# A change to a kernel

A Trainium2 kernel in raw Bass. Each change is traced through the code before it is run; then its result is given, and at the end why.

## The inputs

From the reference program:

~~~python
D_MODEL = 1024
BATCH = 1
SEQ = 256
DEPTH = 2
CHUNK = 128
A_GROUPS = 4
A_GROUP_DIM = 128
A_WIDTH = A_GROUPS * A_GROUP_DIM
B_HEADS = 4
B_HEAD_DIM = 128
B_WIDTH = B_HEADS * B_HEAD_DIM
B_ROT = B_HEAD_DIM // 4
IDX_HEADS = 4
IDX_DIM = 64
IDX_ROT = IDX_DIM // 4
TOPK_MAX = 256
Q_BLOCK = 128
C_WIDTH = 512
CONV_WIDTH = 3
N_BRANCH = 3
D_IN = 2 * A_WIDTH + 3 * B_WIDTH + IDX_HEADS * IDX_DIM + IDX_DIM + IDX_HEADS + 3 * C_WIDTH + N_BRANCH * D_MODEL
N_GROUPS = 4
EXP_PER_GROUP = 8
N_EXPERTS = N_GROUPS * EXP_PER_GROUP
TOP_K_EXP = 2
D_FF_EXPERT = 512
MOE_BLOCK = 128
ROPE_THETA = 500000.0
EPS = 1e-6
NEG = -1e30
kernel_name = "hybrid_gmlp_dsa_shortconv_hiermoe"
_drawn_inputs = setup_inputs
def setup_inputs(seed: int = 0) -> dict:
    key = jax.random.key(seed)
    ks = jax.random.split(key, 20)
    f32 = jnp.float32
    nrm = lambda k, shape, scale: jax.random.normal(k, shape, f32) * scale
    return {
        "x": nrm(ks[0], (BATCH, SEQ, D_MODEL), 1.0),
        "positions": jnp.broadcast_to(jnp.arange(SEQ, dtype=jnp.int32), (BATCH, SEQ)),
        "norm_mix_g": 1.0 + nrm(ks[1], (DEPTH, D_MODEL), 0.02),
        "norm_ffn_g": 1.0 + nrm(ks[2], (DEPTH, D_MODEL), 0.02),
        "norm_final_g": 1.0 + nrm(ks[3], (D_MODEL,), 0.02),
        "w_in": nrm(ks[4], (DEPTH, D_MODEL, D_IN), D_MODEL ** -0.5),
        "gmlp_ws": nrm(ks[5], (DEPTH, A_GROUPS, CHUNK, CHUNK), CHUNK ** -0.5),
        "gmlp_b": 1.0 + nrm(ks[6], (DEPTH, A_GROUPS, CHUNK), 0.02),
        "conv_w": nrm(ks[7], (DEPTH, CONV_WIDTH, C_WIDTH), CONV_WIDTH ** -0.5),
        "w_proj_a": nrm(ks[8], (DEPTH, A_WIDTH, D_MODEL), A_WIDTH ** -0.5),
        "w_proj_b": nrm(ks[9], (DEPTH, B_WIDTH, D_MODEL), B_WIDTH ** -0.5),
        "w_proj_c": nrm(ks[10], (DEPTH, C_WIDTH, D_MODEL), C_WIDTH ** -0.5),
        "w_out": nrm(ks[11], (DEPTH, D_MODEL, D_MODEL), D_MODEL ** -0.5),
        "router_group_w": nrm(ks[12], (DEPTH, D_MODEL, N_GROUPS), D_MODEL ** -0.5),
        "router_group_b": nrm(ks[13], (DEPTH, N_GROUPS), 0.01),
        "router_expert_w": nrm(ks[14], (DEPTH, D_MODEL, N_EXPERTS), D_MODEL ** -0.5),
        "router_expert_b": nrm(ks[15], (DEPTH, N_EXPERTS), 0.01),
        "expert_w_gate": nrm(ks[16], (DEPTH, N_EXPERTS, D_MODEL, D_FF_EXPERT), D_MODEL ** -0.5),
        "expert_w_up": nrm(ks[17], (DEPTH, N_EXPERTS, D_MODEL, D_FF_EXPERT), D_MODEL ** -0.5),
        "expert_w_down": nrm(ks[18], (DEPTH, N_EXPERTS, D_FF_EXPERT, D_MODEL), D_FF_EXPERT ** -0.5),
    }
def setup_inputs(seed=0):
    import zlib
    import numpy as np
    out = dict(_drawn_inputs(seed))
    spreads = {}
    factors = {'norm_final_g': 3.0, 'gmlp_b': 3.575, 'router_group_b': 6.879, 'router_expert_b': 5.078}
    for name, (base, spread) in spreads.items():
        noise = np.random.default_rng([zlib.crc32(name.encode()), seed]).standard_normal(out[name].shape)
        drawn = base * np.exp(spread * noise) if base else spread * noise
        out[name] = __import__('jax').numpy.asarray(drawn.astype(out[name].dtype))
    for name, factor in factors.items():
        out[name] = (out[name] * factor).astype(out[name].dtype)
    return out
~~~

## The kernel

This version passes the check below. Parts that the changes do not touch are left out, as marked.

~~~python
from contextlib import ExitStack
import numpy as np
import concourse.bass as bass
from concourse import mybir
P = 128
ALU = mybir.AluOpType
ACT = mybir.ActivationFunctionType
AX = mybir.AxisListType
F32 = mybir.dt.float32
F32R = mybir.dt.float32r
I32 = mybir.dt.int32
U32 = mybir.dt.uint32
# ... lines 13 to 21 left out
def build_trunk(nc, x_in, positions, norm_mix_g, norm_ffn_g, norm_final_g, w_in, gmlp_ws, gmlp_b, conv_w,
                w_proj_a, w_proj_b, w_proj_c, w_out, router_group_w, router_group_b,
                router_expert_w, router_expert_b, expert_w_gate, expert_w_up, expert_w_down, out):
    _, S, D = x_in.shape
    DEPTH, _, D_IN = w_in.shape
    NT = S // P
    KC = D // P
    HEADS, HD = 4, P
# ... lines 30 to 36 left out
    NE = router_expert_w.shape[2]
    EPG = NE // NG
    FF = expert_w_gate.shape[3]
    FC = FF // P
    BLK = 64
    QB = P // BLK
    TURNED = P + 2 * 2 * QB
    MAIN_PAIRS = NE // QB
    OVER_BLOCKS = (2 * S) // BLK
    TAB_BLOCKS = OVER_BLOCKS + QB
    MAX_PAIRS = MAIN_PAIRS + OVER_BLOCKS // QB
    assert (S, D, NT, KC, FC) == (256, 1024, 2, 8, 4) and TOPK % 8 == 0 and TOPK <= P
# ... lines 49 to 60 left out
    SLOTS = 20
# ... lines 62 to 64 left out
    SLOT = 2048
# ... lines 66 to 73 left out
        return "out", half
    STEPS = list(range(9))
    for half in range(2):
        STEPS += [gate_of(b, half) for b in BRANCHES] + [proj_of(b, half) for b in BRANCHES]
    STEPS += [out_of(0), out_of(1)]
    RESULT = {step: n for n, step in enumerate(STEPS)}
    N_RESULTS = len(STEPS)
    def is_gate(step):
        return step in RESULT and step not in range(9) and step[0] == "gate"
    def token_major(step):
        return step in (G_QI, G_Q, G_K, G_V, G_VA) or is_gate(step)
    USES = []
    for step in STEPS[:-2]:
        USES += [(step, 0), (step, 1)] if step in range(9) or is_gate(step) else [(step, 0)]
    USES += [(out_of(half), part) for part in range(2) for half in range(2)]
    USE = {use: i for i, use in enumerate(USES)}
    MIX_SLOTS = len(USES)
    HALF_USES = [i for i, (step, part) in enumerate(USES) if part == 0 and (token_major(step) or step in (out_of(0), out_of(1)))]
    PAIR_SLOTS = 6 * QB
    STAGES = 6
    RAW0, RAWS = 12, 6
    HIGH_AT = (2, 9, 10, 11)
    HIGHS = len(HIGH_AT)
    GATES_AT, MERGED_AT, EARLY_AT = 6, 8, 3
    def raw_slot(i):
        return RAW0 + (i + RAWS - MIX_SLOTS % RAWS) % RAWS
    def high_slot(i):
        return HIGH_AT[(i + HIGHS - MIX_SLOTS % HIGHS) % HIGHS]
    def raw_use(i):
# ... lines 103 to 109 stand in the diff
    OVER_SLOTS = [pair_slot(LAST, p) for p in range(PAIR_SLOTS)]
    assert len(set(OVER_SLOTS)) == PAIR_SLOTS
    def words_of(i):
        return 4 * N_IDX if USES[i][0] == G_QI else SLOT
    DVE_MIX = 120
    TRIG_READY = 11
    with ExitStack() as ctx:
        place = {}
        def sb(name, shape, dt=F32):
            place[name] = -(-nc.sbuf_base // 32) * 32, shape
            return ctx.enter_context(nc.sbuf_tensor(name, shape, dt))
        def rounded(name):
            offset, shape = place[name]
            return nc.alloc_sbuf_tensor_at(name + "_parts", shape, F32R, offset=offset)
        def psum(name):
            return ctx.enter_context(nc.psum_tensor(name, [P, 2, 512], F32))
        def sem(name):
            return ctx.enter_context(nc.semaphore(name))
        psA, psB, psC, psD = psum("psA"), psum("psB"), psum("psC"), psum("psD")
        ring = sb("ring", [P, RING_SLOTS, SLOT])
        ring_at = place["ring"][0]
        def in_ring(name, slot, words, shape, dt=F32):
            return nc.alloc_sbuf_tensor_at(name, shape, dt, offset=ring_at + 4 * (slot * SLOT + words))
        hT = sb("hT", [P, KC, S])
        low_mem = sb("low_mem", [P, 2048])
        assert [place[name][0] for name in ("hT", "low_mem")] == [ring_at + 4 * SLOT * s for s in (HT_SLOT, LOW_SLOT)]
        x = sb("x", [P, NT, D])
        xn = sb("xn", [P, NT * D])
        rel = sb("rel", [P, HEADS, S])
# ... lines 139 to 144 left out
        ident_w = sb("ident_w", [P, P + NT * 2 * QB], F32R)
        w_sum = sb("w_sum", [P, 2 * NT])
        slot_w = sb("slot_w", [P, 1])[:, :]
        gates = in_ring("gates", GATES_AT, 0, [P, 3, 4, S])
        tmp = in_ring("tmp", GATES_AT + 1, 1024, [P, 1024])
        share1 = in_ring("share1", MERGED_AT, 0, [P, 2048])
        early = [0]
        def early_tile(name, shape, dt=F32):
            words = 1
            for n in shape[1:]:
                words *= n
            early[0] += words
            assert early[0] <= 3 * SLOT
            return in_ring(name, EARLY_AT, early[0] - words, shape, dt)
        idx = early_tile("idx", [P, NT, 3 * P + IH])
        qiT = early_tile("qiT", [P, 2, S])
        kiT = early_tile("kiT", [P, S])
        p0 = early_tile("p0", [P, HEADS, P])
        maskb = early_tile("maskb", [P, NT, S])
        vg = early_tile("vg", [P, NT, WB])
        wsT = early_tile("wsT", [P, HEADS, P])
        bs_all = early_tile("bs_all", [P, WB])
        z = early_tile("z", [P, 4, S + CONV - 1])
        rstd_row = early_tile("rstd_row", [P, S])
        score, work = score_work[:, 0:S], score_work[:, S:2 * S]
        q_tok = share1[:, 0:1024].rearrange("p (t n) -> p t n", t=NT)
        k_tok = share1[:, 1024:2048].rearrange("p (t n) -> p t n", t=NT)
        merged = share1[:, :].rearrange("p (t n) -> p t n", t=NT)
        qT = xn[:, 0:1024].rearrange("p (h s) -> p h s", h=HEADS)
        kT = xn[:, 1024:2048].rearrange("p (h s) -> p h s", h=HEADS)
        v_tok = gates[:, 0].rearrange("p m s -> p (m s)").rearrange("p (t n) -> p t n", t=NT)
# ... lines 176 to 181 stand in the diff
        low_parts = rounded("low_mem")
        hT_low = low_parts[:, :].rearrange("p (c s) -> p c s", c=KC)
        hT_high = rounded("hT")
        merged_high, merged_low = hT_high, (hT_low[:, 0:4, :], hT_low[:, 4:8, :])
        xn_parts = rounded("xn")
        ya_high, yb_low = [xn_parts[:, i * 1024:(i + 1) * 1024].rearrange("p (c s) -> p c s", c=4) for i in range(2)]
        branch_high = (ya_high, ybT, rounded("rel"))
        branch_low = (rounded("uT"), yb_low, rounded("ycT"))
        xT = uT[:, :, :].rearrange("p h s -> p (h s)").rearrange("p (c n) -> p c n", c=KC)
        ybT_plain = nc.alloc_sbuf_tensor_at("ybT_plain", [P, 1024], F32, offset=place["ybT"][0])
        hidT = ybT_plain[:, 0:512].rearrange("p (c n) -> p c n", c=FC)
        hid = ybT_plain[:, 512:1024]
        silu = score_work[:, :]
        y_main, y_final = [part[:, :, :].rearrange("p (a h) s -> p a (h s)", a=2) for part in (branch_high[2], branch_low[0])]
        sel = sel_mem[:, :].rearrange("p (t j n) -> p t j n", t=NT, j=QB)
        sel_plain = sel_mem[:, :].bitcast(F32).rearrange("p (t n) -> p t n", t=NT)
        gfin = in_ring("gfin", FINAL_AT, 0, [P, D])[:, :]
        rstd_diag = ycT[:, 0, :].rearrange("p (t n) -> p t n", t=NT)
        ident = sb("ident", [P, P])
        before = sb("before", [P, P])
        ones = sb("ones", [P, P])
        before_r = sb("before_r", [P, P], F32R)
        ones_r = sb("ones_r", [P, P], F32R)
        causal = sb("causal", [P, S])
        iota = sb("iota", [P, NE])
        slots1 = sb("slots1", [P, BLK])
        thresholds = sb("thresholds", [P, S // BLK - 1])
        FFN_COLS = DEPTH * (KC + CONV * 4)
        rows = sb("rows", [FFN_COLS + DEPTH * KC, P])
        cols = sb("cols", [P, FFN_COLS + DEPTH * KC])
        g_ffn_all = sb("g_ffn_all", [P, DEPTH, KC])
        g_ffn = sb("g_ffn", [P, KC])
        rg_all = sb("rg_all", [P, DEPTH, KC, NG])
        re_all = sb("re_all", [P, DEPTH, KC, NE])
        rgb_all = sb("rgb_all", [P, DEPTH, NG])
        reb_all = sb("reb_all", [P, DEPTH, NE])
        r_w = sb("r_w", [P, KC, N_ROUTE])
# ... lines 219 to 273 left out
        npair = sb("npair", [P, OVER_BLOCKS // QB])
# ... lines 275 to 281 left out
        landed = [sem(f"landed{s}") for s in range(SLOTS)]
# ... lines 283 to 295 left out
        pair_freed = sem("pair_freed")
# ... lines 297 to 382 left out
        block = ctx.enter_context(nc.Block())
        def alone(eng):
            eng.sem_inc(passed)
        def wait_used(eng, l, i):
            if i in HALF_USES:
                eng.wait_ge(half_used, l * len(HALF_USES) + HALF_USES.index(i) + 1)
            else:
                eng.wait_ge(mixed, l * N_RESULTS + RESULT[USES[i][0]] + 1)
        def slot(s, n):
            return ring_slots[s][:, 0:n]
        def unit_slots(unit):
            return [2 * unit, 2 * unit + 1]
        def high_and_low(i):
            return [slot_parts[s][:, 0:words_of(i)] for s in (high_slot(i), raw_slot(i))]
        def mix_slot(i):
            return slot(raw_slot(i), words_of(i))
        def sync_program(sp):
            for t in range(NT):
                sp.dma_start(x[:, t, :], x_in[0, t * P:(t + 1) * P, :]).then_inc(x_landed, 16)
            for l in range(DEPTH):
                over = over_next if l else 0
                done = over + l * MAIN_PAIRS
                def load(src, s, words, done_sem):
                    dst = slot(s, words)
                    if len(src.shape) == 3:
                        dst = dst.rearrange("p (c n) -> p c n", c=src.shape[1])
                    sp.dma_start(dst, src).then_inc(done_sem, 16)
                def load_mix(i):
                    if i >= RAWS:
# ... lines 412 to 418 stand in the diff
                        n = N_IDX if step == G_QI else WB
                        w, col = w_in, GROUPS[step]
                    elif step[0] == "gate":
                        w, col = w_in, C_GATE + D * step[1] + WB * step[2]
                    elif step[0] == "proj":
                        w, col, half = (w_proj_a, w_proj_b, w_proj_c)[step[1]], WB * step[2], 0
                    else:
# ... lines 426 to 445 stand in the diff
                    load_main(s)
                for i in range(MIX_SLOTS):
                    load_mix(i)
                    if l == 0 and i == RAWS - 1:
                        router_loads(sp)
                    if USES[i] == (G_K, 0) and l:
                        sp.wait_ge(pair_freed, done * STAGES)
                    if USES[i] == (G_CX, 0):
                        sp.dma_start(ws_raw[:, :, :], gmlp_ws.rearrange("l g t s -> l t g s")[
                            l:l + 1].rearrange("l t g s -> t (l g) s")).then_inc(ws_landed, 16)
                        sp.dma_start(bs_all[:, :], gmlp_b.rearrange("l g t -> l (g t)")[
                            l:l + 1].to_broadcast([P, WB])).then_inc(ws_landed, 16)
                    if USES[i] in ((G_CC, 0), (G_CB, 0)):
                        load_ahead((G_CC, G_CB).index(USES[i][0]))
                    if USES[i][1] == 0 and USES[i][0] in [gate_of(b, 1) for b in BRANCHES]:
                        if USES[i][0][1] == BRANCHES[0]:
                            sp.wait_ge(yaT_done, l + 1)
                            sp.wait_ge(pT_ps, l * 2 + 2)
                            sp.wait_ge(dve_out, l * len(on_dve) + 1 + on_dve.index(G_CB))
                        load_ahead(EARLY_AT + BRANCHES.index(USES[i][0][1]))
                def load_raw(i):
                    wait_used(sp, l, i)
                    load_main(raw_slot(i))
                def load_high(i):
                    wait_used(sp, l, i)
                    load_main(high_slot(i))
                load_raw(MIX_SLOTS - 6)
                sp.wait_ge(merged_done, l * 2 + 2)
                load_main(GATES_AT)
                load_main(GATES_AT + 1)
                load_raw(MIX_SLOTS - 5)
                sp.wait_ge(merged_ps, l * 2 + 2)
                load_main(MERGED_AT)
                for i in range(MIX_SLOTS - 4, MIX_SLOTS):
                    load_high(i)
                    load_raw(i)
# ... lines 482 to 493 stand in the diff
                over_next = sp.value_load(pairs_i[0:1, bass.ds(l + 1, 1)], min_val=0, max_val=(l + 1) * OVER_BLOCKS // QB)
                end = over_next + (l + 1) * MAIN_PAIRS
                with sp.If(over_next > over):
# ... lines 497 to 507 stand in the diff
                sp.wait_ge(final_done, t + 1)
                sp.dma_start(out[0, t * P:(t + 1) * P, :], xn[:, t * D:(t + 1) * D]).then_inc(out_stored, 16)
            sp.wait_ge(out_stored, 16 * NT)
        def router_loads(sp):
            with nc.allow_non_contiguous_dma(reason="a few gains"):
                sp.dma_start(g_ffn_all[:, :, :], norm_ffn_g.rearrange("l (p c) -> p l c", c=KC)).then_inc(router_landed, 16)
                for l in range(DEPTH):
                    sp.dma_start(rg_all[:, l], router_group_w.rearrange("l (c p) n -> l p c n", p=P)[l]).then_inc(router_landed, 16)
                    sp.dma_start(re_all[:, l], router_expert_w.rearrange("l (c p) n -> l p c n", p=P)[l]).then_inc(router_landed, 16)
                sp.dma_start(rgb_all[:, :, :].rearrange("p l n -> p (l n)"),
                              router_group_b.rearrange("(a l) n -> a (l n)", a=1).to_broadcast([P, DEPTH * NG])).then_inc(router_landed, 16)
                sp.dma_start(reb_all[:, :, :].rearrange("p l n -> p (l n)"),
                              router_expert_b.rearrange("(a l) n -> a (l n)", a=1).to_broadcast([P, DEPTH * NE])).then_inc(router_landed, 16)
        def pool_program(pool):
            gp = nc.gpsimd
            gp.memset(ones[:, :], 1.0).then_inc(ones_set, 1)
            gp.memset(ident[:, :], 0.0).then_inc(zeroed, 1)
            gp.memset(before[:, :], 0.0).then_inc(zeroed, 1)
            gp.memset(causal[:, :], 0.0).then_inc(zeroed, 1)
            gp.memset(cumA[:, :], 0.0)
            gp.memset(cumB[:, :], 0.0)
            gp.memset(glog[:, :, :], TAKEN)
            for j in range(ROT):
                gp.memset(inv_freq[:, j:j + 1], float(np.float32(ROPE_THETA) ** np.float32(-j * 2.0 / (2 * ROT))))
            gp.iota(slots1[:, :], pattern=[[1, BLK]], base=1, channel_multiplier=0, allow_small_or_imprecise_dtypes=True)
            gp.iota(iota[:, :], pattern=[[1, NE]], base=0, channel_multiplier=0, allow_small_or_imprecise_dtypes=True)
            gp.iota(bidx[:, :], pattern=[[1, TAB_BLOCKS]], base=0, channel_multiplier=0, allow_small_or_imprecise_dtypes=True)
            gp.iota(thresholds[:, :], pattern=[[BLK, S // BLK - 1]], base=BLK, channel_multiplier=0, allow_small_or_imprecise_dtypes=True)
# ... lines 536 to 542 left out
            for l in range(DEPTH):
                pool.wait_ge(wsT_act, l + 1)
                alone(pool)
                gp.affine_select(out=wsT[:, :, :], in_=wsT[:, :, :], compare_op=ALU.is_ge, fill=0.0, base=0,
                                 pattern=[[0, HEADS], [1, P]], channel_multiplier=-1).then_inc(tri_done, 1)
        def scalar_program(act):
            sc = nc.scalar
            act.dma_start(rows[0:DEPTH * KC, :], norm_mix_g.rearrange("l (c p) -> (l c) p", p=P)).then_inc(rows_landed, 16)
            act.dma_start(rows[DEPTH * KC:FFN_COLS, :], conv_w.rearrange("l k (c p) -> (l k c) p", p=P)).then_inc(rows_landed, 16)
# ... lines 552 to 556 left out
            for l in range(DEPTH):
# ... lines 558 to 564 left out
                def mixing_norm():
                    if l:
                        act.wait_ge(pair_freed, start * STAGES)
                    act.wait_ge(setup_done, 1)
                    for i in range(2):
                        high(unit_slots(0)[i])
                        for b in (2 * i, 2 * i + 1):
                            act.wait_ge(hT_ps, l * 4 + b + 1)
                            even_bank((psC, psD)[i], b, hT_high, cols[:, l * KC:(l + 1) * KC])
# ... lines 574 to 583 left out
                def router_norm():
# ... lines 585 to 599 left out
                    for t in range(NT):
                        ins = sc.activation(xn[:, t * D:(t + 1) * D].rearrange("p (c q) -> p c q", c=KC),
                                            x[:, t, :].rearrange("p (q c) -> p c q", c=KC), ACT.Copy, scale=rstd[:, t:t + 1])
                    ins.then_inc(xn_act, 1)
                def high(*uses):
                    for i in uses:
                        act.wait_ge(staged[raw_slot(i) - RAW0], 16 * (l * RAW_USES[raw_slot(i)] + raw_use(i)))
# ... lines 607 to 685 left out
                high(*unit_slots(12))
                act.wait_ge(yaT_done, l + 1)
                sc.activation(ya_high, uT[:, :, :], ACT.Copy).then_inc(branch_act, 1)
                gate(BRANCHES[2], 0)
                for unit in (13, 14, 15):
                    high(*unit_slots(unit))
                for i, branch in enumerate(BRANCHES):
                    gate(branch, 1)
                    high(*unit_slots(16 + i))
                merged_part(0)
                high(*unit_slots(19))
                merged_part(1)
                router_norm()
                act.wait_ge(route_args, l + 1)
                sc.activation(ex[:, :, :], ex[:, :, :], ACT.Exp).then_inc(route_exp, 1)
                def y_rounded(g, n, to):
                    sc.activation(to[:, 0, :], psC[:, n, :], ACT.Copy).then_inc(y_act, 1)
                def turned_choice(g):
                    sc.activation(selT, psD[:, 1, 0:NT * TURNED].rearrange("p (t n) -> p t n", t=NT)[:, :, 0:P],
                                  ACT.Copy).then_inc(selT_act, 1)
                def pair(g, first=False, gather_next=True):
                    if not first:
                        act.wait_ge(scatter_ps[0], g)
                        y_rounded(g - 1, 1, y_main)
                    act.wait_ge(selT_ps, g + 1)
                    for j in range(QB):
                        o = slice(j * BLK, (j + 1) * BLK)
                        own = psD[o, 1, P + j:P + j + NT * (TURNED + 2 * QB)].rearrange("p (t n) -> p t n", t=NT)[:, :, 0:2 * QB:QB]
# ... lines 714 to 720 stand in the diff
                        sc.activation(hidT[:, 2 * k:2 * k + 2, :].rearrange("p c n -> p (c n)"), (psD, psB)[k][:, 0, 0:2 * P],
                                      ACT.Copy).then_inc(hidT_act, 1)
                    if not first:
                        act.wait_ge(scatter_ps[1], g)
                    if not gather_next:
                        turned_choice(g)
                    act.wait_ge(pair_freed, g * STAGES + STAGES)
                    y_rounded(g, 0, y_main)
                for i in range(MAIN_PAIRS - 1):
                    pair(start + i, i == 0, i < MAIN_PAIRS - 2)
                act.wait_ge(pairs_known, l + 2)
                alone(act)
                over_next = act.value_load(pairs_i[0:1, bass.ds(l + 1, 1)], min_val=0, max_val=(l + 1) * OVER_BLOCKS // QB)
                end = over_next + (l + 1) * MAIN_PAIRS
                with act.Fori(0, nc.s_assert_within(over_next - over + 1, 1, MAX_PAIRS - LAST)) as i:
                    pair(start + LAST + i, gather_next=False)
                y_rounded(end - 1, 1, y_final)
            sqrt_table()
            act.wait_ge(x_added, end * 2 + 1)
            sc.activation(xn[:, 0:D], x[:, 0, :], ACT.Square, accum_out=ss[:, 0:1]).then_inc(ss_act, 1)
            act.wait_ge(inv_dve, 3 * DEPTH + 1)
            sc.activation(rstd[:, :], inv[:, :], ACT.Sqrt).then_inc(root, 1)
        def vector_program(dve):
            v = nc.vector
            count = [0]
            def setup(ins):
                count[0] += 1
                ins.then_inc(setup_link, 1)
                dve.wait_ge(setup_link, count[0])
# ... lines 750 to 759 left out
            def angles():
# ... lines 761 to 774 left out
                assert count[0] == TRIG_READY
            def variance(src, scale, step):
                step(v.tensor_scalar(var[:, :], src, scale, EPS, ALU.mult, ALU.add))
# ... lines 778 to 784 left out
            for l in range(DEPTH):
                linked = [0]
                def link(ins, wait_alone=False):
# ... lines 788 to 790 left out
                    if wait_alone:
                        alone(dve)
# ... lines 793 to 797 left out
                def parameters():
                    dve.wait_ge(router_landed, 16 * (3 + 2 * DEPTH))
                    v.tensor_copy(g_ffn[:, :], g_ffn_all[:, bass.ds(l, 1), :].rearrange("p l c -> p (l c)"))
                    gain = cols[:, FFN_COLS + l * KC:FFN_COLS + (l + 1) * KC].unsqueeze(2)
                    v.tensor_tensor(r_w[:, :, 0:NG], rg_all[:, l], gain.to_broadcast([P, KC, NG]), ALU.mult)
                    v.tensor_tensor(r_w[:, :, NG:], re_all[:, l], gain.to_broadcast([P, KC, NE]), ALU.mult)
                    v.tensor_copy(r_b[:, 0:NG], rgb_all[:, bass.ds(l, 1), :].rearrange("p l n -> p (l n)"))
                    v.tensor_copy(r_b[:, NG:], reb_all[:, bass.ds(l, 1), :].rearrange("p l n -> p (l n)")).then_inc(layer_params, 1)
# ... lines 806 to 809 left out
                def mixing_norm():
                    for b in range(4):
# ... lines 812 to 814 left out
                        for c in range(2):
                            m = 2 * b + c
                            ins = v.scalar_tensor_tensor(hT_low[:, m, :], (psC, psD)[b // 2][:, b % 2, c * S:(c + 1) * S],
                                                         cols[:, l * KC + m:l * KC + m + 1], hT_high[:, m, :],
# ... lines 819 to 892 left out
                for b, pr, nk in ((0, p0, P), (1, rel, S)):
                    dve.wait_ge(logit_ps, l * 2 + b + 1)
                    if b == 0:
                        src = psD[:, 0, :].rearrange("p (h s) -> p h s", h=HEADS)
                        link(v.scalar_tensor_tensor(pr[:, :, 0:nk], src, LOGIT_SCALE,
                                                    maskb[:, b:b + 1, 0:nk].to_broadcast([P, HEADS, nk]), ALU.mult, ALU.add))
                    else:
                        for r in range(2):
                            src = psC[:, r, :].rearrange("p (h s) -> p h s", h=2)
                            ins = v.scalar_tensor_tensor(pr[:, 2 * r:2 * r + 2, 0:nk], src, LOGIT_SCALE,
# ... lines 903 to 935 left out
                for k in range(CONV):
                    for m in range(4):
                        wk = cols[:, (DEPTH * KC + l * 4 * CONV) + k * 4 + m:(DEPTH * KC + l * 4 * CONV) + k * 4 + m + 1]
# ... lines 939 to 1046 left out
                def choose(i, g):
                    blk = i * QB
                    iota_b = slots1[:, :].unsqueeze(1).unsqueeze(1).to_broadcast([P, NT, QB, BLK])
                    v.tensor_tensor(sel, pos_tab[:, :, bass.ds(blk, QB)].unsqueeze(3).to_broadcast([P, NT, QB, BLK]),
                                    iota_b, ALU.is_equal).then_inc(sel_ready, 1)
                def choose_weights(i):
                    blk = i * QB
                    v.tensor_copy(ident_w[:, P:].rearrange("p (t h j) -> p t h j", t=NT, h=2),
                                  wt_parts[:, :, :, bass.ds(blk, QB)]).then_inc(pair_w_ready, 1)
# ... lines 1056 to 1095 left out
                def pair_rest(g, gather_next, beside_down=None):
                    dve.wait_ge(pair_freed, g * STAGES + 4)
# ... lines 1098 to 1106 left out
                def pair_count():
# ... lines 1108 to 1112 left out
                    link(v.tensor_scalar(npair[:, :], bidx[:, 0:OVER_BLOCKS:QB], total[:, 0:1], None, ALU.is_lt))
                    link(v.tensor_reduce(total[:, :], npair[:, :], AX.X, ALU.add))
                    link(v.scalar_tensor_tensor(pairs_f[:, :], total[:, :], 0.0, pairs_f[:, :], ALU.add, ALU.add))
                    v.tensor_copy(pairs_i[:, bass.ds(l + 1, 1)], pairs_f[:, :]).then_inc(pairs_known, 1)
                def overflow_experts():
                    src, dst = cumA, cumB
                    for s in (1, 2, 4, 8, 16):
                        link(v.tensor_tensor(dst[:, 16:], src[:, 16:], src[:, 16 - s:16 + NE - s], ALU.add))
                        src, dst = dst, src
                    cum = src[:, 16:].unsqueeze(1).to_broadcast([P, TAB_BLOCKS, NE])
# ... lines 1123 to 1148 left out
                add_half(start + LAST - 2, 0, psA)
                y_rest(start + LAST - 2, 1, y_main)
                choose_next(LAST - 1, start + LAST - 1)
                pair_rest(start + LAST - 1, False)
                dve.wait_ge(pairs_known, l + 2)
                alone(dve)
                over_next = dve.value_load(pairs_i[0:1, bass.ds(l + 1, 1)], min_val=0, max_val=(l + 1) * OVER_BLOCKS // QB)
                end = over_next + (l + 1) * MAIN_PAIRS
                with dve.Fori(0, nc.s_assert_within(over_next - over + 1, 1, MAX_PAIRS - LAST)) as i:
# ... lines 1158 to 1178 left out
        def tensor_program(pe):
# ... lines 1180 to 1187 left out
            for l in range(DEPTH):
                over = over_next if l else 0
                done = over + l * MAIN_PAIRS
# ... lines 1191 to 1194 left out
                def product(o, xs, ws, weights_stationary, start, stop):
                    for i, (a, b) in enumerate(TERMS):
                        first, second = (ws[b], xs[a]) if weights_stationary else (xs[a], ws[b])
                        ins = te.matmul(o, first, second, start=start and i == 0, stop=stop and i == len(TERMS) - 1)
# ... lines 1199 to 1213 left out
                def route(half, t):
                    for c in range(4 * half, 4 * half + 4):
                        ins = te.matmul(psB[:, t, 0:N_ROUTE], hT[:, c, t * P:(t + 1) * P], r_w[:, c, :],
                                        start=c == 0, stop=c == KC - 1)
                    return ins
                def norm_transposes():
                    pe.wait_ge(x_landed, 16 * NT)
                    pe.wait_ge(x_added, done * 2 + 1)
# ... lines 1222 to 1230 left out
                def group(step):
# ... lines 1232 to 1234 left out
                    if step == G_QI:
                        for i in range(2):
                            use = USE[step, i]
                            w = [part.rearrange("p (c n) -> p c n", c=4) for part in high_and_low(use)]
                            for a, b in TERMS:
                                for c in range(4):
# ... lines 1241 to 1249 left out
                                    for t in range(NT):
                                        ins = te.matmul(ps[:, t, 0:n], (hT_high, hT_low)[a][:, k, t * P:(t + 1) * P], w[b][:, c, :],
                                                        start=(a, b) == (0, 0) and k == 0, stop=(a, b) == (1, 0) and k == KC - 1)
                            ins.then_inc((half_used, mixed)[i], 1)
                        return
                    if token_major(step):
                        for i in range(2):
                            w = split(USE[step, i])
                            for c in range(4):
                                k = 4 * i + c
                                for t in range(NT):
                                    ins = product(ps[:, t, 0:n], [h[:, k, t * P:(t + 1) * P] for h in (hT_high, hT_low)],
                                                  [wp[:, c, :] for wp in w], False, k == 0, k == KC - 1)
# ... lines 1263 to 1265 left out
                    for m in range(4):
                        for c in range(KC):
                            ins = product(ps[:, m // 2, (m % 2) * S:(m % 2 + 1) * S], [h[:, c, :] for h in (hT_high, hT_low)],
                                          [wp[:, c % 4, m * P:(m + 1) * P] for wp in w[c // 4]], True, c == 0, c == KC - 1)
# ... lines 1270 to 1292 left out
                def head_transposes(src, ps, ready, freed, done_sem):
                    pe.wait_ge(ready, l + 1)
                    freed()
                    for h in range(HEADS):
                        for t in range(NT):
                            o = (h % 2) * S + t * P
                            ins = te.transpose(ps[:, h // 2, o:o + P], src[:, t, h * HD:(h + 1) * HD], ident[:, :])
# ... lines 1300 to 1391 left out
                for part in range(2):
                    for half in range(2):
# ... lines 1394 to 1399 left out
                        for t in range(NT):
                            for c in range(4):
                                m = 4 * part + c
                                o = slice(t * P, (t + 1) * P)
                                ins = product((psA, psB)[n % 2][:, t, :], [merged_high[:, m, o], merged_low[part][:, c, o]],
                                              [wp[:, c, :] for wp in w], False, m == 0, m == KC - 1)
# ... lines 1406 to 1408 left out
                                    pe.wait_ge(dve_out, l * len(on_dve) + 1 + on_dve.index(RESULT[out_of(0)]))
                                    for u in range(NT):
                                        route_transposes(psC[:, u, :], range(4), u)
                        if part == 0:
                            ins.then_inc(half_used, 1)
                        if part == 0 and half == 0:
                            merged_transposes(1)
                        if part == 1:
                            ins.then_inc(mixed, 1)
                pe.wait_ge(x_mixed, l * 2 + 2)
                route_transposes(psD[:, 0, :], range(4, 8), 0)
                pe.wait_ge(layer_params, l + 1)
                for t in range(NT):
                    pe.wait_ge(routeT_act, l * 4 + t + 1)
                    route(0, t)
                pe.wait_ge(dve_out, (l + 1) * len(on_dve))
                route_transposes(psD[:, 1, :], (4, 5), 1)
                route_transposes(psC[:, 0, :], (6, 7), 1)
                pe.wait_ge(routeT_act, l * 4 + 3)
                route(1, 0).then_inc(route_ps, 1)
                pe.wait_ge(routeT_act, l * 4 + 4)
                pe.wait_ge(routeT_dve, l + 1)
                route(1, 1).then_inc(route_ps, 1)
                spin(15)
                pe.wait_ge(members, l + 1)
                for o, w, t, start, stop in ((0, before_r, 0, True, True), (1, ones_r, 0, True, False), (1, before_r, 1, False, True),
                                             (2, ones_r, 0, True, False), (2, ones_r, 1, False, True)):
                    ins = te.matmul(psD[:, 0, o * NE:(o + 1) * NE], w[:, :], member[:, t, :], start=start, stop=stop)
                ins.then_inc(rank_ps, 1)
# ... lines 1438 to 1447 stand in the diff
                        for t in range(NT):
                            o = t * D + c * P
                            ins = te.matmul(psA[:, b, (c % 4) * P:(c % 4 + 1) * P], xn[:, o:o + P],
# ... lines 1451 to 1458 stand in the diff
                            ins = te.matmul(psB[j * BLK:(j + 1) * BLK, o, :], xT[:, 4 * half + c, j * BLK:(j + 1) * BLK], w[:, c, :],
# ... lines 1460 to 1466 stand in the diff
                                w = slot(at[j], SLOT).rearrange("p (c n) -> p c n", c=2)
                                ins = te.matmul(psC[j * BLK:(j + 1) * BLK, n, :], hidT[:, 2 * k + c, j * BLK:(j + 1) * BLK],
                                                w[:, c, n * 512:(n + 1) * 512], start=k == 0 and c == 0, stop=k == 1 and c == 1)
                    ins.then_inc(pair_freed, 1)
                def scatter(g, n, last=False):
                    ps = psB if last and n else psA
                    y = y_final if last and n else y_main
                    if n == 0:
                        pe.wait_ge(selT_act, g + 1)
                    elif not last:
                        pe.wait_ge(x_added, g * 2 + 2)
                    pe.wait_ge(y_dve, g * 2 + n + 1)
                    for t in range(NT):
                        te.matmul(ps[:, t, :], selT[:, t, :], y[:, 0, :], start=True, stop=False)
                        ins = te.matmul(ps[:, t, :], selT[:, t, :], y[:, 1, :], start=False, stop=True)
                    ins.then_inc(scatter_ps[n], 1)
                def pair(g, i, first, gather_next, tail=False):
                    pe.wait_ge(xT_done, g * 2 + 1)
                    gate_up(i, 0, tail)
                    pe.wait_ge(xT_done, g * 2 + 2)
                    if not first:
                        scatter(g - 1, 0)
                    gate_up(i, 1, tail)
                    if gather_next and not first:
                        scatter(g - 1, 1)
                    pe.wait_ge(pair_w_ready, g + l + 1)
                    for t in range(NT):
                        ins = te.matmul(psD[:, 1, t * TURNED:(t + 1) * TURNED], sel[:, t].rearrange("p j n -> p (j n)"), ident_w[:, :],
                                        start=True, stop=True)
                    ins.then_inc(selT_ps, 1)
                    gate_up(i, 2, tail)
                    gate_up(i, 3, tail)
# ... lines 1499 to 1505 left out
                    for k in range(2):
                        for c in (2 * k, 2 * k + 1):
                            ins = te.transpose((psD, psB)[k][:, 0, c % 2 * P:(c % 2 + 1) * P], hid[:, c::FC], ident[:, :])
# ... lines 1509 to 1511 left out
                    for k in range(2):
                        pe.wait_ge(hidT_act, g * 2 + k + 1)
                        down(i, k, tail)
                pe.wait_ge(xn_act, l + 1)
                pe.wait_ge(sel_ready, done + l + 1)
                gather(0)
                gather(1)
                for i in range(MAIN_PAIRS - 1):
                    pair(done + i, i, i == 0, i < LAST - 1)
                pe.wait_ge(pairs_known, l + 2)
                alone(pe)
                over_next = pe.value_load(pairs_i[0:1, bass.ds(l + 1, 1)], min_val=0, max_val=(l + 1) * OVER_BLOCKS // QB)
                end = over_next + (l + 1) * MAIN_PAIRS
                with pe.Fori(0, nc.s_assert_within(over_next - over + 1, 1, MAX_PAIRS - LAST)) as i:
                    g = done + LAST + i
# ... lines 1527 to 1530 left out
                    pair(g, i, False, False, tail=True)
# ... lines 1532 to 1548 left out
_INS = ['x', 'positions', 'norm_mix_g', 'norm_ffn_g', 'norm_final_g', 'w_in', 'gmlp_ws', 'gmlp_b', 'conv_w',
        'w_proj_a', 'w_proj_b', 'w_proj_c', 'w_out', 'router_group_w', 'router_group_b',
        'router_expert_w', 'router_expert_b', 'expert_w_gate', 'expert_w_up', 'expert_w_down']
def kernel(**inputs):
# ... lines 1553 to 1556 left out
    for name in _INS:
        a = np.ascontiguousarray(inputs[name])
        arrays[f"in_{name}_dram"] = a
        args.append(nc.dram_tensor(f"in_{name}_dram", a.shape, mybir.dt.from_np(a.dtype), kind="ExternalInput").ap())
    shape = tuple(inputs['x'].shape)
    args.append(nc.dram_tensor("out_0_dram", shape, F32, kind="ExternalOutput").ap())
# ... lines 1563 to 1565 left out
~~~

## The check

Each version is built for the chip and then run in the instruction-level simulator with its race detector on. The run must end, and the outputs must be finite and agree with the reference within bounds. A version can fail by a data race, a semaphore race, a deadlock, NaN or inf, wrong values, a read of memory that it has not written, or a refusal by the build. The simulator fills memory that was never written with NaN and refuses most reads of bytes that still belong to an earlier tile. The race detector takes semaphore waits and drains, with what follows from them, as order. Queue order serves between TensorE's matmuls and transposes, except in the row-tile case below; on another engine it does not order a compute instruction's write after an earlier compute instruction's read, whatever the distance. It also counts as data races, when nothing orders them, two engines on one PSUM bank and 32-partition quadrant, reads included; two matmuls from different row tiles of one tiling mode into one bank and quadrant; and two Pool instructions in which different Q7 cores both read or both write the same 16 partitions, the cores being counted from each operand's start partition. A wait on an engine's compute instruction covers its earlier compute instructions. Most reads of SBUF or PSUM bytes last written under another tensor's name are refused, padding included.

## Change 1, to the kernel above

~~~diff
--- before.py
+++ after.py
@@ -103,7 +103,20 @@
         return sum(1 for k in range(i + 1) if raw_slot(k) == raw_slot(i))
     RAW_USES = [sum(1 for i in range(MIX_SLOTS) if raw_slot(i) == s) for s in range(SLOTS)]
     MAIN_SLOTS = MAIN_PAIRS * PAIR_SLOTS
-    LOADS = [sum(1 for n in range(MAIN_SLOTS) if n % SLOTS == s) for s in range(SLOTS)]
+    SINGLES_TO, SINGLES_FROM = SLOTS + 2 * QB, MAIN_SLOTS - 2 * PAIR_SLOTS
+    def stage_of(p):
+        return 2 * (p // (2 * QB)) + p % 2
+    def part_of(k, j):
+        return 2 * QB * (k // 2) + 2 * j + k % 2
+    def doubled(n):
+        return SINGLES_TO <= n < SINGLES_FROM
+    def signals(n):
+        return not (doubled(n) and n % 2)
+    def signalled(n):
+        return n - n % 2 if doubled(n) else n
+    LOADS = [sum(1 for n in range(MAIN_SLOTS) if n % SLOTS == s and signals(n)) for s in range(SLOTS)]
+    ARRIVAL = [(signalled(n) % SLOTS, sum(1 for m in range(signalled(n) + 1) if m % SLOTS == signalled(n) % SLOTS and signals(m)))
+               for n in range(MAIN_SLOTS)]
     def pair_slot(i, p):
         return (i * PAIR_SLOTS + p) % SLOTS
     LAST = MAIN_PAIRS - 1
@@ -176,6 +189,7 @@
         pT = gates[:, 1:3].rearrange("p g m s -> p (g m s)")[:, 0:3 * WB].rearrange(
             "p (k h q) -> p k h q", k=3, h=HEADS)
         ws_raw = gates[:, 2].rearrange("p m s -> p (m s)")[:, WB:2 * WB].rearrange("p (h s) -> p h s", h=HEADS)
+        ring_pairs = [in_ring(f"slots{s}", s, 0, [P, 2 * SLOT]) for s in range(0, SLOTS, 2)]
         ring_slots = [in_ring(f"slot{s}", s, 0, [P, SLOT]) for s in range(SLOTS)]
         slot_parts = {s: in_ring(f"parts{s}", s, 0, [P, SLOT], F32R)
                       for s in list(HIGH_AT) + list(range(RAW0, RAW0 + RAWS))}
@@ -412,7 +426,7 @@
                         wait_used(sp, l, i - RAWS)
                     elif l:
                         sp.wait_ge(pair_freed, ((l - 1) * MAIN_PAIRS + LAST - 1) * STAGES
-                                   + (raw_slot(i) - pair_slot(LAST - 1, 0)) // QB + 1)
+                                   + stage_of((raw_slot(i) - pair_slot(LAST - 1, 0)) % SLOTS) + 1)
                     step, half = USES[i]
                     n = WB
                     if step in range(9):
@@ -426,20 +440,17 @@
                         w, col = w_out, WB * step[1]
                     src = w.rearrange("l (c p) n -> l p c n", p=P)[l:l + 1, :, 4 * half:4 * half + 4, col:col + n]
                     load(src.rearrange("l p c n -> p (l c) n"), raw_slot(i), 4 * n, staged[raw_slot(i) - RAW0])
-                def load_part(p, experts, s):
-                    k, j = p // QB, p % QB
-                    e = experts[j]
-                    if k < 4:
-                        w = (expert_w_gate, expert_w_up)[k % 2]
-                        src = w.rearrange("l e (p c) n -> (l e) p (c n)", c=KC)[
-                            bass.ds(e, 1), :, SLOT * (k // 2):SLOT * (k // 2 + 1)]
+                def load_part(p, experts, s, whole=False):
+                    kind, j, half = p // (2 * QB), p % (2 * QB) // 2, p % 2
+                    w = (expert_w_gate, expert_w_up, expert_w_down)[kind]
+                    src = w.rearrange("l e (p c) n -> (l e) p (c n)", c=(KC, KC, FC)[kind])[bass.ds(experts[j], 1), :, :]
+                    if whole:
+                        sp.dma_start(ring_pairs[s // 2][:, :], src.rearrange("e p n -> (e p) n")).then_inc(landed[s], 16)
                     else:
-                        src = expert_w_down.rearrange("l e (p c) n -> (l e) p (c n)", c=FC)[
-                            bass.ds(e, 1), :, SLOT * (k - 4):SLOT * (k - 3)]
-                    load(src.rearrange("e p n -> (e p) n"), s, SLOT, landed[s])
+                        load(src[:, :, SLOT * half:SLOT * (half + 1)].rearrange("e p n -> (e p) n"), s, SLOT, landed[s])
                 def load_main(n):
                     i, p = n // PAIR_SLOTS, n % PAIR_SLOTS
-                    load_part(p, [l * NE + i * QB + j for j in range(QB)], n % SLOTS)
+                    load_part(p, [l * NE + i * QB + j for j in range(QB)], n % SLOTS, doubled(n))
                 def load_ahead(s):
                     if l:
                         sp.wait_ge(pair_freed, done * STAGES)
@@ -482,12 +493,20 @@
                 load_main(LOW_SLOT)
                 sp.wait_ge(route_ps, (l + 1) * NT)
                 load_main(HT_SLOT)
-                for n in range(SLOTS, MAIN_SLOTS):
+                def wait_freed(n):
                     i, p = (n - SLOTS) // PAIR_SLOTS, (n - SLOTS) % PAIR_SLOTS
-                    if p % QB == 0:
-                        sp.wait_ge(pair_freed, (done + i) * STAGES + p // QB + 1)
-                        alone(sp)
-                    load_main(n)
+                    sp.wait_ge(pair_freed, (done + i) * STAGES + stage_of(p) + 1)
+                    alone(sp)
+                for first in range(SLOTS, MAIN_SLOTS, 2 * QB):
+                    if doubled(first):
+                        wait_freed(first + 1)
+                        for j in range(QB):
+                            load_main(first + 2 * j)
+                    else:
+                        for half in range(2):
+                            wait_freed(first + half)
+                            for j in range(QB):
+                                load_main(first + 2 * j + half)
                 sp.wait_ge(pairs_known, l + 2)
                 sp.wait_ge(over_known, l + 1)
                 alone(sp)
@@ -497,11 +516,11 @@
                     with sp.Fori(0, nc.s_assert_within(over_next - over, 0, OVER_BLOCKS // QB)) as i:
                         experts = [sp.value_load(over_i[0:1, bass.ds(i * QB + j, 1)], min_val=0, max_val=NE - 1)
                                    for j in range(QB)]
-                        for p in range(PAIR_SLOTS):
-                            if p % QB == 0:
-                                sp.wait_ge(pair_freed, (done + LAST + i) * STAGES + p // QB + 1)
-                                alone(sp)
-                            load_part(p, [l * NE + e for e in experts], OVER_SLOTS[p])
+                        for k in range(STAGES):
+                            sp.wait_ge(pair_freed, (done + LAST + i) * STAGES + k + 1)
+                            alone(sp)
+                            for j in range(QB):
+                                load_part(part_of(k, j), [l * NE + e for e in experts], OVER_SLOTS[part_of(k, j)])
             sp.wait_ge(pair_freed, (end - 1) * STAGES + 1)
             sp.dma_start(gfin, norm_final_g.rearrange("(a d) -> a d", a=1).to_broadcast([P, D])).then_inc(gfin_landed, 16)
             for t in range(NT):
@@ -714,7 +733,7 @@
                         sc.activation(w_sum[o, :].rearrange("p (t h) -> p t h", t=NT), own, ACT.Copy, accum_out=slot_w[o, :])
                     if gather_next:
                         turned_choice(g)
-                    act.wait_ge(pair_freed, g * STAGES + 3)
+                    act.wait_ge(pair_freed, g * STAGES + 2)
                     sc.activation(silu, psB[:, 0, :], ACT.Silu).then_inc(silu_act, 1)
                     for k in range(2):
                         act.wait_ge(hidT_ps, g * 2 + k + 1)
@@ -1438,10 +1457,11 @@
                 spin(3)
                 def expert_arrived(i, p, tail):
                     s = OVER_SLOTS[p] if tail else pair_slot(i, p)
-                    count = l * LOADS[s] + (LOADS[s] + i if tail else (i * PAIR_SLOTS + p) // SLOTS + 1)
-                    if s in OVER_SLOTS:
+                    at, nth = (s, LOADS[s] + i) if tail else ARRIVAL[i * PAIR_SLOTS + p]
+                    count = l * LOADS[at] + nth
+                    if at in OVER_SLOTS:
                         count = count + over
-                    pe.wait_ge(landed[s], count * 16)
+                    pe.wait_ge(landed[at], count * 16)
                     return s
                 def gather(b):
                     for c in range(4 * b, 4 * b + 4):
@@ -1451,8 +1471,8 @@
                                             sel_plain[:, t, :], start=t == 0, stop=t == NT - 1)
                     ins.then_inc(gather_ps, 1)
                 def gate_up(i, k, tail):
-                    half, o = k // 2, k % 2
-                    at = [expert_arrived(i, k * QB + j, tail) for j in range(QB)]
+                    half, o = k % 2, k // 2
+                    at = [expert_arrived(i, part_of(k, j), tail) for j in range(QB)]
                     for c in range(4):
                         for j in range(QB):
                             w = slot(at[j], SLOT).rearrange("p (c n) -> p c n", c=4)
@@ -1460,7 +1480,7 @@
                                             start=half == 0 and c == 0, stop=half == 1 and c == 3)
                     ins.then_inc(pair_freed, 1)
                 def down(i, k, tail):
-                    at = [expert_arrived(i, (4 + k) * QB + j, tail) for j in range(QB)]
+                    at = [expert_arrived(i, part_of(4 + k, j), tail) for j in range(QB)]
                     for c in range(2):
                         for n in range(2):
                             for j in range(QB):
~~~

### Trace

**Step 1. Hunks in order.**
- Helpers: `SINGLES_TO`, `SINGLES_FROM`, `stage_of`, `part_of`, `doubled`, `signals`, `signalled`. `LOADS` is recounted and `ARRIVAL` is added (waits on `landed`).
- New SBUF names `slots0`, `slots2`, ... of `[P, 2 * SLOT]` alias the ring as `ring_pairs`.
- `load_mix`: the `pair_freed` value uses `stage_of`.
- `load_part`/`load_main`: part order becomes (kind, expert, half). A whole-matrix DMA goes into `ring_pairs[s // 2]` and increments `landed[s]`.
- The main reload loop goes by fours, doubled or single.
- The overflow loop goes by stage.
- ACT: the silu wait drops from +3 to +2.
- PE: `expert_arrived` uses `ARRIVAL`; `gate_up` swaps half and bank; `down` uses `part_of`.

**Step 2. Constants.** `BLK` = 64, so `QB` = 2. `NE` = 32, so `MAIN_PAIRS` = 16. `PAIR_SLOTS` = 12, `SLOTS` = 20, `MAIN_SLOTS` = 192, `STAGES` = 6. `SINGLES_TO` = 24 and `SINGLES_FROM` = 168, so parts 24..167 are doubled. `OVER_SLOTS` is (180 + p) % 20, which gives slots 0..11.

**Step 3. Do the part maps agree?** `part_of(k, j)` = 4(k // 2) + 2j + k % 2. Stage 0 gives parts 0, 2; stage 1 gives 1, 3; stage 2 gives 4, 6; stage 5 gives 9, 11. `stage_of` returns those stages: `stage_of(6)` = 2 and `stage_of(11)` = 5. `load_part(6)` has kind 1 (up), j = 1, half 0. `gate_up(i, 2)` has o = 1, half 0 and reads `part_of(2, 1)` = 6. These match.

**Step 4. Accumulation and xT in the new stage order.** Stages 0 and 1 fill `psB` bank 0 and stages 2 and 3 fill bank 1. Each starts at half 0, c = 0 and stops at half 1, c = 3. Stage 1 now reads xT chunks 4..7, and `pe.wait_ge(xT_done, g * 2 + 2)` stands before `gate_up(i, 1, tail)`, so the data is there. The lower half of xT is now read until stage 2 rather than stage 1; could the next pair's copy overwrite it early? That copy needs `gather_ps`. Inside `pair`, no gather appears before `gate_up(i, 3, tail)`; the place for one is in the lines left out after it, or before the next pair. PE matmuls complete in program order, so the copy comes after every read. No fault there.

**Step 5. Silu moved earlier.** `act.wait_ge(pair_freed, g * STAGES + 2)` is met once bank 0 has both halves. PE then writes bank 1 of `psB`, a different bank from the one ACT reads. The previous reader of `silu` is the producer of `hid`, which feeds PE's transposes for g-1, ahead of that pair's `down` increments. Those precede 6g + 2. DVE's printed wait `g * STAGES + 4` still means both up halves. Ordered.

**Step 6. Reload order and freeing.**
- first = 20: `wait_freed(20)` has i = 0, p = 0 and value 1, then parts 20, 22 go to slots 0, 2. `wait_freed(21)` has value 2, then 21, 23 go to slots 1, 3. Stage 0 read slots 0, 2 and stage 1 read 1, 3.
- first = 24: `wait_freed(25)` has p = 5, stage 3 and value 4. Parts 24 and 26 write slots 4, 5 and 6, 7, the up parts of pair 0, last read at stage 3.
- A middle trip, first = 100: `wait_freed(101)` has 81 = 6 * 12 + 9, p = 9, stage 5; slots 0..3 were pair 6's down parts.
- Last, first = 188: `wait_freed(188)` has 168, pair 14 p = 0, stage 0; 189 waits for stage 1.

Each wait is for a pair before the one that needs the load, so SP and PE do not wait on each other in a circle. `load_mix` in layer 1: slots 12..17 minus 8 give 4..9, hence stages 2, 3, 2, 3, 4, 5 of pair 14, which agree with `part_of`.

**Step 7. Landed counts.** Part 24 is slot 4. Slot 4 had part 4, so `ARRIVAL[24]` is (4, 2). Part 25 maps to the same pair, so its wait is on `landed[4]`, not on `landed[5]`. Part 44, at slot 4 again, has count 3. Part 165 resolves to 164, slot 4. Parts 168..191 signal alone, so 169 waits on `landed[9]`, whose count skips the doubled loads. For the tail, `LOADS[s]` equals the nth of part 180 + p. The `at in OVER_SLOTS` test agrees within each even-odd pair because the set is 0..11. A later increment of a `landed` entry comes only after PE has waited for the earlier one through `pair_freed`, so two increments cannot fill one count.

**Step 8. The whole-matrix DMA's shape.** `src` is `[1, P, KC * 512]` = 4096 words for gate and up, and 4 * 1024 = 4096 for down; `2 * SLOT` = 4096. Doubled n is a multiple of 4 plus 2j, hence even, and n % 20 is even, so `ring_pairs[s // 2]` covers slots s and s + 1. The largest start is slot 18, ending with slot 19. In bounds, fp32 to fp32, 128 partitions on both sides. No new SBUF space is taken, since the tensors are placed at given offsets.

**Step 9. Under which name are the new bytes written and read?** The writer is `sp.dma_start(ring_pairs[s // 2][:, :], ...)`, tensor `slots4` for part 24. The reader is `w = slot(at[j], SLOT)...` in `gate_up`, and `slot` returns `ring_slots[s][:, 0:n]`, tensor `slot4`. These are separate `alloc_sbuf_tensor_at` handles over the same bytes. The check refuses most reads of bytes last written under another tensor's name. Does any write under `slot4` or `slot5` come between? The only loads of those slots are `load_part` and, for slots 12..17, `load_mix`; part 24 takes the `whole` arm, so no.

Do printed parts of the original cross names? Single loads write `slot{s}` through `load` and are read as `slot{s}`. Split weights are read in `high_and_low` through `slot_parts`. The hidden activations are viewed through `ybT_plain` alone. `merged_high` and `hT_high` are one handle. No printed line reads bytes whose last write was under another name.

**Step 10. First meeting.** Pairs 0 and 1 use parts 0..23, all single, so they run. Pair 2, `gate_up(2, 0)`, waits for `landed[4]` and `landed[6]` at 2 * 16, both satisfied. Its first matmul then reads `slot4` over bytes owned by `slots4`. This happens in layer 0 on every schedule.

**Step 11. Weighing.** Stage order, PSUM banks, freeing and semaphore counts all hold on the printed lines. The one fault found is the name mismatch between `ring_pairs` and `ring_slots`, met at pair 2 whatever the timing. The forecast is a refused read of bytes that belong to another tensor. The residual doubt is whether the check treats these fixed-offset handles as different owners.

Verdict before the run: it reads memory that it has not written, or goes out of bounds (chance of passing: 17 in 100).

### Result

The version read memory that it had not written, or went out of bounds.

~~~text
RuntimeError: Attempt to read data for sbuf tensor slot4_76 (id: 48) accessed memory that's potentially conflicting with
  - slots4_64 (line 145, 
~~~

## Trying a fix

Step 9 found this fault and step 10 its first meeting: slot4_76 is the read through slot(at[j], SLOT), and slots4_64 is the whole-matrix write through ring_pairs. The message is cut after line 145. The repair must read doubled parts under the name that their load wrote.

~~~diff
--- before.py
+++ after.py
@@ -1463,5 +1463,7 @@
                         count = count + over
                     pe.wait_ge(landed[at], count * 16)
-                    return s
+                    if not tail and doubled(i * PAIR_SLOTS + p):
+                        return ring_pairs[s // 2][:, s % 2 * SLOT:(s % 2 + 1) * SLOT]
+                    return slot(s, SLOT)
                 def gather(b):
                     for c in range(4 * b, 4 * b + 4):
@@ -1476,5 +1478,5 @@
                     for c in range(4):
                         for j in range(QB):
-                            w = slot(at[j], SLOT).rearrange("p (c n) -> p c n", c=4)
+                            w = at[j].rearrange("p (c n) -> p c n", c=4)
                             ins = te.matmul(psB[j * BLK:(j + 1) * BLK, o, :], xT[:, 4 * half + c, j * BLK:(j + 1) * BLK], w[:, c, :],
                                             start=half == 0 and c == 0, stop=half == 1 and c == 3)
@@ -1485,5 +1487,5 @@
                         for n in range(2):
                             for j in range(QB):
-                                w = slot(at[j], SLOT).rearrange("p (c n) -> p c n", c=2)
+                                w = at[j].rearrange("p (c n) -> p c n", c=2)
                                 ins = te.matmul(psC[j * BLK:(j + 1) * BLK, n, :], hidT[:, 2 * k + c, j * BLK:(j + 1) * BLK],
                                                 w[:, c, n * 512:(n + 1) * 512], start=k == 0 and c == 0, stop=k == 1 and c == 1)
~~~

Parts 24 to 167 are now read under ring_pairs, at the half that matches their slot; single loads and the tail keep their old name. Bytes, counts and waits stay as they were. The risk is the change back to singles at part 168, where one half of a pair tensor is rewritten while the other is read; this is safe if ownership goes by bytes, as the check says. A pass is likely. Chance of passing: 86 in 100.

The patched version passed the check.

The run confirms that the mismatch of names was what the check refused, and it shows no other fault. No address, count or wait changes, so the program moves the same bytes as before, and the patch only quiets the check; the patched version was not run on a chip. Nothing of the change is given up: doubled loads, the new stage order and the earlier silu wait all stay. The rewriting of single halves from part 168 on also passed.

## Why change 1 failed

The rule comes from the check: most reads of bytes last written under another tensor's name are refused, even where both tensors lie at the same offset. Each call of `in_ring` makes a tensor of its own. Before the change, `load_part` wrote through `load`, hence through the same `slot` from which PE reads, so writer and reader shared one tensor.

On a chip (not run) the code gives the same addresses and `landed` orders the matmul behind the load, so only the checker objects.

The trace in hindsight. Steps 9 and 10 decided it, and both hold. Recounted: `ARRIVAL[24]` is (4, 2); part 101 gives 81 = 6 * 12 + 9, stage 5; part 165 waits on `landed[4]`; the whole matrix is 4096 words, equal to `2 * SLOT`.

The message settles step 11's doubt: handles at fixed offsets do count as different owners. The patched version keeps the stage order, freeing and counts of steps 3 to 8, so the check accepts them too. Step 5's account of who reads `silu`, and step 4's place for the next gather, rested on lines left out.

To carry over. When a change adds a wider view over a buffer and writes through it, check that each read of bytes that it wrote last goes through the same tensor or a slice of it, until they are written again under another name; a separate allocation at the same offset is another owner to this check, however well semaphores order the accesses.
